# A change to a kernel

A Trainium2 kernel in Tile for eight cores. Each change is traced through the code before it is run; then its result is given, and at the end why.

## The inputs

From the reference program:

~~~python
D_MODEL = 1024
BATCH = 1
SEQ = 512
DEPTH = 2
GRID_W = 64
CTX_LEN = 256
D_MIX = D_MODEL
CONV_W = D_MIX // 4
CONV_GROUPS = 4
CONV_K = 31
GLA_W = D_MIX // 4
GLA_HEADS = 4
GLA_DV = GLA_W // GLA_HEADS
GLA_DK = GLA_DV // 2
GLA_RANK = 16
GLA_GATE_NORM = 16.0
GLA_CHUNK = 64
ATT_W = D_MIX - CONV_W - GLA_W
HEAD_DIM = 64
N_HEADS = ATT_W // HEAD_DIM
N_KV_HEADS = 2
Q_BLOCK = 128
ROPE_BASE = 10000.0
ROT_FREQS = HEAD_DIM // 4
D_FF = 2816
N_MOD = 9
EPS = 1e-6
IN_SIZES = (CONV_W, CONV_W, GLA_HEADS * GLA_DK, GLA_HEADS * GLA_DK, GLA_W, GLA_W,
            GLA_RANK, GLA_RANK, ATT_W, N_KV_HEADS * HEAD_DIM, N_KV_HEADS * HEAD_DIM)
IN_WIDTH = sum(IN_SIZES)
kernel_name = "hymba_style_conv_gla_gqa_macaron_dit"
_drawn_inputs = setup_float32
def setup_float32(seed: int = 0) -> dict:
    key = jax.random.key(0)
    ks = jax.random.split(key, 20)
    nrm = lambda k, shape, s: jax.random.normal(k, shape, jnp.float32) * s
    D = D_MODEL
    return {
        "x": nrm(ks[0], (BATCH, SEQ, D), 1.0),
        "c": nrm(ks[1], (BATCH, D), 1.0),
        "ctx": nrm(ks[2], (BATCH, CTX_LEN, D), 1.0),
        "c_ctx": nrm(ks[3], (D,), 1.0),
        "w_ada": nrm(ks[4], (DEPTH, D, N_MOD * D), 0.5 * D ** -0.5),
        "b_ada": nrm(ks[5], (DEPTH, N_MOD * D), 0.02),
        "g_norm": 1.0 + nrm(ks[6], (DEPTH, 3, D), 0.02),
        "w_ffn_in": nrm(ks[7], (DEPTH, 2, D, 2 * D_FF), D ** -0.5),
        "w_ffn_out": nrm(ks[8], (DEPTH, 2, D_FF, D), D_FF ** -0.5),
        "w_in": nrm(ks[9], (DEPTH, D, IN_WIDTH), D ** -0.5),
        "w_out": nrm(ks[10], (DEPTH, D_MIX, D), D_MIX ** -0.5),
        "w_dw": nrm(ks[11], (DEPTH, CONV_K, CONV_W), CONV_K ** -0.5),
        "b_dw": nrm(ks[12], (DEPTH, CONV_W), 0.02),
        "conv_norm_g": 1.0 + nrm(ks[13], (DEPTH, CONV_W), 0.02),
        "conv_norm_b": nrm(ks[14], (DEPTH, CONV_W), 0.02),
        "w_gla_gate": nrm(ks[15], (DEPTH, 2, GLA_RANK, GLA_HEADS * GLA_DK), GLA_RANK ** -0.5),
        "b_gla_gate": nrm(ks[16], (DEPTH, 2, GLA_HEADS * GLA_DK), 0.1),
        "gla_norm_g": 1.0 + nrm(ks[17], (DEPTH, GLA_HEADS, GLA_DV), 0.02),
        "q_norm_g": 1.0 + nrm(ks[18], (DEPTH, HEAD_DIM), 0.02),
        "k_norm_g": 1.0 + nrm(ks[19], (DEPTH, HEAD_DIM), 0.02),
    }
def setup_float32(seed=0):
    import zlib
    import numpy as np
    out = dict(_drawn_inputs(seed))
    spreads = {}
    factors = {'ctx': 2.811,
     'g_norm': 6.318,
     'b_dw': 43.465,
     'conv_norm_g': 64.0,
     'conv_norm_b': 64.0,
     'b_gla_gate': 8.0,
     'gla_norm_g': 8.0,
     'q_norm_g': 8.0,
     'k_norm_g': 8.0}
    for name, (base, spread) in spreads.items():
        noise = np.random.default_rng([zlib.crc32(name.encode()), seed]).standard_normal(out[name].shape)
        drawn = base * np.exp(spread * noise) if base else spread * noise
        out[name] = __import__('jax').numpy.asarray(drawn.astype(out[name].dtype))
    for name, factor in factors.items():
        out[name] = (out[name] * factor).astype(out[name].dtype)
    return out
def setup_inputs():
    return {k: jnp.asarray(v).astype(jnp.bfloat16) for k, v in setup_float32(0).items()}
~~~

## The kernel

This version passes the check below. Parts that the changes do not touch are left out, as marked.

~~~python
import math
import ml_dtypes
import numpy as np
import concourse.bass as bass
from concourse import mybir
BF = mybir.dt.bfloat16
HF = mybir.dt.float16
F32 = mybir.dt.float32
U8 = mybir.dt.uint8
AL = mybir.AluOpType
AF = mybir.ActivationFunctionType
X = mybir.AxisListType.X
G = [list(range(8))]
EPS = 1e-6
C3 = ("core_a", "core_b", "hbm")
MB = ((0, 128), (128, 128), (256, 96))
def input_shard_spec():
    return {
        "x": (None, None, C3),
        "ctx": (None, None, C3),
        "g_norm": (None, None, C3),
        "w_ffn_out": (None, None, C3, None),
        "w_out": (None, None, C3),
        "w_dw": (None, None, C3),
        "b_dw": (None, C3),
        "conv_norm_g": (None, C3),
        "conv_norm_b": (None, C3),
    }
def _consts():
    c = {}
    eye = np.eye(128, dtype=np.float32)
    rot = np.zeros((128, 128), np.float32)
    for hd in range(2):
        for ax in range(2):
# ... lines 35 to 44 left out
    sin = np.repeat(np.sin(ang)[:, :, None, :], 2, axis=2).reshape(512, 64).T
    cos = np.concatenate([cos, cos], 0)
    sin = np.concatenate([sin, sin], 0)
    c["h"] = np.concatenate([eye, rot, cos, sin], 1).astype(np.float16)
    sel2 = np.zeros((128, 2), np.float32)
    sel2[:64, 0] = 1
    sel2[64:, 1] = 1
    bo4 = np.zeros((128, 4), np.float32)
    for q in range(4):
        bo4[32 * q : 32 * q + 32, q] = 1
    id32 = np.tile(np.eye(32, dtype=np.float32), (4, 1))
    rep = np.zeros((128, 128), np.float32)
    rep[:32] = id32.T
    c["f"] = np.concatenate([eye, sel2, bo4, np.ones((128, 2), np.float32), id32, rep, np.kron(np.eye(2), np.ones((64, 64)))], 1).astype(ml_dtypes.bfloat16)
    selc = np.zeros((8, 128, 8), np.float32)
    for p in range(8):
        for r in range(8):
            if r // 2 == p // 2:
                selc[p, :, r] = 1
    c["selc"] = selc
    j = np.arange(128)[:, None]
    i = np.arange(128)[None, :]
    same = (j // 64) == (i // 64)
    m = np.stack([same & (j <= i), same & (j >= i)], 1)
    c["mask"] = m.astype(np.uint8)
    return c
class Sched:
    def __init__(self):
        self.t = 0.0
        self.dve = 0.0
        self.evt = {}
        self.gens = []
        self.n = 0
    def signal(self, key, lat=0.0):
        self.evt[key] = max(self.t, self.dve if lat < 0 else 0) + abs(lat)
    def spawn(self, gen, prio=1, delay=0.0):
        self.n += 1
        self.gens.append([prio, self.n, self.t + delay, None, gen])
    def ready(self, g):
        if g[3] is None:
            return g[2]
        return max(g[2], self.evt[g[3]]) if g[3] in self.evt else None
    def run(self, rec):
        while self.gens:
            cand = [(self.ready(g), g) for g in self.gens]
            cand = [(r, g) for r, g in cand if r is not None]
            assert cand, [g[3] for g in self.gens]
            now = [g for r, g in cand if r <= self.t]
            if not now:
                self.t = min(r for r, g in cand)
                continue
            g = min(now, key=lambda g: (g[0], g[1]))
            loc = g[4].gi_frame.f_locals if g[4].gi_frame else {}
            name = g[4].gi_code.co_name
            if name == "stream" or len(g) < 6:
                g[5:] = [name + "_".join(str(loc[v]) for v in ("c", "i", "j", "k", "n", "key", "js") if v in loc)]
            rec.label = g[5]
            try:
                r = next(g[4])
            except StopIteration:
                self.gens.remove(g)
                continue
            if isinstance(r, str):
                g[3] = r
                g[2] = self.t
                continue
            pe, dve, lat = r
            g[3] = None
            self.t += pe
            end = self.t
            if dve:
                self.dve = max(self.dve, self.t) + dve
                end = self.dve
            g[2] = end + lat
OFF = {
    "": -518, "stream0": -290, "stream2": 1, "stream0_0_0": 579, "stream1_0_0": -257, "stream2_0_0": -17,
    "ada_gen0_['mod00']_(0, 1)": 209, "ffn0_0_0": 82, "zeros": -701, "act_blockact0000": 299,
    "act_blockact0001": -660, "act_blockact0002": 1188, "ffn1_0_0": 212, "ada_gen0_['gate00']_(2,)": 57,
    "act_blockact1000": -578, "ffn_out0_0_0": -1782, "ada_gen0_['mod01']_(3, 4)": -533, "y_out": 148,
    "act_blockact1001": -451, "act_blockact1002": 1210, "ffn2_0_0": 544, "ffn_res0_0_0": -37,
    "act_blockact2000": 2894, "ffn_out1_0_0": 170, "prep": -239, "stream0_0_1": -13,
    "ada_gen0_['gate01']_(5,)": 642, "act_blockact2001": -2170, "act_blockact2002": -1664, "ffn_out2_0_0": -57,
    "ffn_res1_0_0": 1809, "stream1_0_1": -280, "win0_0": -696, "ffn_res2_0_0": -255, "vgate0_0": -37,
    "qkrope0_0": 270, "glu0_0": 1399, "stream2_0_1": -57, "conv0_256": 276, "win1_0": 1270,
    "ada_gen0_['mod02']_(6, 7)": 243, "ada_gen0_['gate02', 'ada0done']_(8,)": -200, "gla0_256": 182,
    "vgate1_0": 1563, "qkrope1_0": 372, "glu1_0": -454, "att0_0": 265, "win2_0": 370, "vgate2_0": 1978,
    "qkrope2_0": -63, "glu2_0": -1028, "conv0_512": 1600, "ada_gen1_['mod10']_(0, 1)": -435, "wout0_0": 352,
    "att1_0": 233, "att2_0": 2140, "gla0_512": 1689, "stream0_0_2": 24, "ffn0_0_1": 4841, "wout1_0": -574,
    "act_blockact0010": -101, "wout2_0": 25, "act_blockact0011": 4278, "act_blockact0012": 130, "stream1_0_2": 3,
    "stream2_0_2": 137, "ffn_out0_0_1": 395, "ada_gen1_['gate10']_(2,)": -428, "ada_gen1_['mod11']_(3, 4)": 297,
    "ffn1_0_1": 273, "ffn_res0_0_1": 164, "act_blockact1010": -793, "stream0_1_0": -1874,
    "act_blockact1011": -279, "act_blockact1012": 772, "ffn2_0_1": 3124, "ada_gen1_['gate11']_(5,)": -915,
    "ada_gen1_['mod12']_(6, 7)": -54, "ada_gen1_['gate12']_(8,)": -257, "act_blockact2010": 1276,
    "ffn_out1_0_1": 637, "act_blockact2011": 282, "act_blockact2012": -375, "ffn0_1_0": 137, "ffn_res1_0_1": 171,
    "act_blockact0100": 707, "ffn_out2_0_1": -774, "stream1_1_0": -811, "act_blockact0101": 27,
    "act_blockact0102": -308, "ffn_out0_1_0": -68, "ffn_res2_0_1": 1704, "stream2_1_0": 1232, "ffn1_1_0": 1490,
    "ffn_res0_1_0": -16, "act_blockact1100": -125, "act_blockact1101": -613, "act_blockact1102": 185,
    "stream0_1_1": -281, "ffn2_1_0": -6, "ffn_out1_1_0": -83, "act_blockact2100": -1301, "act_blockact2101": 834,
    "act_blockact2102": -769, "win0_1": 113, "ffn_res1_1_0": -16, "vgate0_1": -75, "qkrope0_1": -338,
    "stream1_1_1": -671, "ffn_out2_1_0": 590, "ffn_res2_1_0": 63, "win1_1": 284, "stream2_1_1": -3582,
    "vgate1_1": -1640, "qkrope1_1": 13, "glu1_1": -1441, "win2_1": -802, "vgate2_1": -1400, "qkrope2_1": -255,
    "glu2_1": 4, "conv1_512": -929, "att1_1": -1698, "att2_1": 2998, "gla1_512": -71, "wout1_1": 67,
    "wout2_1": 1283, "stream1_1_2": 449, "stream2_1_2": -369, "ffn1_1_1": -181, "act_blockact1110": -154,
    "act_blockact1111": 32, "act_blockact1112": 458, "ffn2_1_1": -82, "act_blockact2110": -498,
    "ffn_out1_1_1": -230, "act_blockact2111": 1599, "act_blockact2112": 79, "ffn_out2_1_1": 155,
    "ffn_res1_1_1": -26, "ffn_res2_1_1": -72,
}
class Rec:
    LN = 1280
    def __init__(self, nc, P):
        self.nc = nc
        self.ops = []
        self.acc = {}
        self.masks = {}
        self.tag = {}
        self.fixed = {}
    def region(self, ap):
        key = (ap.tensor.name, ap.offset, tuple(map(tuple, ap.ap)))
        if key in self.masks:
            return self.masks[key]
        row = self.rows[ap.tensor.name]
        p0, f0 = divmod(ap.offset, row)
        f0 = int(f0)
        dims = list(ap.ap)
        np_ = dims[0][1]
        m = 1
        for st, n in reversed(dims[1:]):
            if st == 0 or n == 1:
                continue
            if st < 0:
                f0 += st * (n - 1)
                st = -st
            if st == 1 and m == 1:
                m = (1 << n) - 1
                continue
            r = 0
            for k in range(n):
                r |= m << (k * st)
            m = r
        out = (ap.tensor.name, p0, p0 + np_, m << f0)
        self.masks[key] = out
        return out
    rows = {}
    def add(self, eng, fn, outs, ins, dur, lat, kind=None, fixed=None, dma=0.0):
        i = len(self.ops)
        o = dict(label=self.label, i=i, eng=eng, fn=fn, dur=dur, lat=lat, kind=kind, preds={}, succs=[], fixed=fixed, dma=dma)
        o["w"] = [self.region(a) for a in outs]
        o["r"] = [self.region(a) for a in ins]
        for isw, regs in ((False, o["r"]), (True, o["w"])):
            for t, p0, p1, m in regs:
                for j, jw, q0, q1, m2 in self.acc.get(t, ()):
                    if j == i or not (isw or jw):
                        continue
                    if t not in self.psum and (q1 <= p0 or p1 <= q0 or not (m & m2)):
                        continue
                    raw = jw and not isw
                    o["preds"][j] = o["preds"].get(j, False) or raw or (isw and jw)
        for t, p0, p1, m in o["r"]:
            self.acc.setdefault(t, []).append((i, False, p0, p1, m))
        for t, p0, p1, m in o["w"]:
            lst = self.acc.setdefault(t, [])
            if t in self.psum:
                lst[:] = [a for a in lst if not a[1] or a[0] == i]
                lst[:] = [a for a in lst if a[1]]
            lst[:] = [a for a in lst if not (a[2] >= p0 and a[3] <= p1 and (a[4] & ~m) == 0 and a[0] != i)]
            lst.append((i, True, p0, p1, m))
        self.ops.append(o)
        return o
    psum = set()
    label = ""
    def run(self, S, PO, SP, prio=None):
        ops = self.ops
        for o in ops:
            for j in o["preds"]:
                ops[j]["succs"].append(o["i"])
        self.release = {}
        for _ in range(self.passes):
            order, start, fin = self.plan(prio)
            self.release = {
                o["i"]: min((start[k] for k in o["succs"]), default=0.0) - self.ahead
                for o in ops if o["kind"] == "ld" and o["fixed"] is None
            }
        order, start, fin = self.plan(prio)
        self.issue(order, S, PO, SP)
    def plan(self, prio):
# ... lines 230 to 232 left out
        for o in reversed(ops):
            cp[o["i"]] = o["dur"] + o["lat"] + max((cp[k] for k in o["succs"]), default=0.0)
        tiles = {}
        for o in ops:
# ... lines 237 to 257 left out
        def pe_time(o, s_, commit=False):
            k = int((s_ + self.phase) // 3413.3)
            w = cols.get(k - 1, 0) >= 2975
            w2 = w and cols.get(k - 2, 0) >= 2975
            d = max(o["cols"] * (0.513 if w2 else 0.4167 if w else 0.8333), 26 if o["cols"] < 64 else 0)
            if s_ > free["PE"] + 5:
                d += o["mrows"] * (0.4167 if w else 0.8333)
            if commit:
                cols[k] = cols.get(k, 0) + o["cols"] * o["krows"] / 128
            return d
# ... lines 268 to 275 left out
        def ready(o):
            r = 0.0
            for j, hard in o["preds"].items():
                p = ops[j]
                if p["eng"] == o["eng"] and p["eng"] in ("PE",):
                    r = max(r, start[j])
                elif p["eng"] == o["eng"]:
                    r = max(r, fin[j] - p["lat"] + 120 if p["kind"] not in ("x", "ld") else fin[j])
                elif hard:
                    r = max(r, fin[j])
                else:
                    r = max(r, fin[j] - (p["lat"] if p["kind"] not in ("x", "ld") else 0) + 100)
            return r
        banks = [[t for t in {r[0] for r in o["w"] + o["r"]} if t in self.psum] for o in ops]
# ... lines 290 to 295 left out
        while avail:
# ... lines 297 to 300 left out
            for i in avail:
                o = ops[i]
                e = o["eng"]
                if e == "PE" and glue is not None and i != glue:
                    continue
                s_ = max(r0[i], free[e])
                ok = True
                for t in news[i]:
                    if t not in held:
                        tag = self.tag[t][0]
                        f = slots[tag]
                        if not f or nxt[tag] != gen[t]:
                            ok = False
                            break
                        s_ = max(s_, min(f))
                if not ok:
                    continue
                if e in ("DVE", "ACT"):
                    for t in banks[i]:
                        if t in port and port[t][0] != e:
                            s_ = max(s_, port[t][1] + 130)
                if o["kind"] == "ld" and o["fixed"] is None:
                    s_ = max(s_, dma - 1200, self.dma1, self.release.get(i, 0.0))
                elif o["kind"] in ("A", "B") and o["kind"] != table:
                    s_ += self.LN
# ... lines 326 to 329 left out
            assert bye, "no slot"
            best = min(bye.values())
            best = (best[0], best[1], best[2])
            s_, _, i = best
# ... lines 334 to 336 left out
            for t in {w[0] for w in o["w"]}:
                if t in self.tag and t not in held:
                    f = slots[self.tag[t][0]]
                    f.remove(min(f))
                    nxt[self.tag[t][0]] += 1
                    held[t] = 0.0
# ... lines 343 to 363 left out
            if o["kind"] == "x":
                free[e] = s_ + 60
                d0 = max(dma, s_ + 330)
                dma = d0 + o["dma"]
                fin[i] = dma + 480
            elif o["kind"] == "ld":
                if o["fixed"] is not None:
                    fin[i] = o["fixed"]
                else:
                    if gate is not None:
                        free["POOL"] = max(free["POOL"], s_) + 190
                    free[e] = s_ + 380
                    d0 = max(dma, s_ + 1200)
                    dma = d0 + o["dma"]
                    fin[i] = dma + 1000 + o["margin"]
# ... lines 379 to 384 left out
            for t in {r[0] for r in o["w"] + o["r"]}:
                left[t] -= 1
                if t in self.tag:
                    held[t] = max(held[t], fin[i] + 50)
                    if left[t] == 0:
                        slots[self.tag[t][0]].append(held[t])
# ... lines 391 to 395 left out
        assert sum(not isinstance(k, tuple) for k in order) == n
        self.makespan = max(fin)
        self.order = order
        self.start, self.fin = start, fin
        return order, start, fin
    def issue(self, order, S, PO, SP):
        ops = self.ops
        for k in order:
            if isinstance(k, tuple):
                if k[0] == "tab":
                    S.preload_act_table_set("silu_and_others" if k[1] == "A" else "natural_log_exp_and_others")
                elif k[2] is not None:
                    dst, src = ops[k[1]]["ldst"], ops[k[2]]["src"]
                    PO.tensor_scalar(out=first(dst), in0=first(src), scalar1=0.0, scalar2=None, op0=AL.mult)
            else:
                ops[k]["fn"]()
# ... lines 412 to 417 left out
def first(ap):
    while len(ap.shape) > 2:
        ap = ap[:, 0]
    return ap[0:1, 0:1]
class Eng:
    def __init__(self, rec, real, name):
        self.rec, self.real, self.name = rec, real, name
    def __getattr__(self, method):
        real, rec, name = self.real, self.rec, self.name
        def call(*a, **k):
# ... lines 428 to 440 left out
            if method == "matmul":
                f32 = a[1].dtype == F32
                dur, lat = max(26, nfree * 0.513) * (4 if f32 else 1), 198
            elif method == "transpose":
                dur, lat = max(26, nfree * 0.513), 198
            elif name == "ACT":
                nf = nfree
                dur, lat = (51 if ps_in else 95) + nf * 0.833, 140
                f = a[2] if len(a) > 2 else k.get("func")
                if method == "activation":
                    kind = "B" if f in (AF.Ln, AF.Exp) else "A" if f in (AF.Tanh, AF.Silu) else None
            elif name == "POOL":
                lat = 150
# ... lines 454 to 492 left out
def kernel(tc, ins, outs):
# ... lines 494 to 496 left out
    V, S, PE, PO = (
        Eng(rec, e, q) for e, q in ((nc.vector, "DVE"), (nc.scalar, "ACT"), (nc.tensor, "PE"), (nc.gpsimd, "POOL"))
    )
    SP = nc.sync
    SPR = Eng(rec, SP, "SP")
# ... lines 502 to 507 left out
    ET = mybir.EngineType
# ... lines 509 to 512 left out
    ):
        def known(t, shape, tag=None, bufs=1, psum=False):
            r = 1
            for q in shape[1:]:
                r *= q
            n = t[:].tensor.name
            rec.rows[n] = r
            if tag:
                rec.tag[n] = (tag, bufs)
            if psum:
                rec.psum.add(n)
            return t
        def pt(shape, dt, name):
            return known(P.tile(shape, dt, name=name, tag=name), shape)
        def wt(shape, dt, name, bufs=2):
            return known(W.tile(shape, dt, name=name, tag=name, bufs=bufs), shape, name, bufs)
        def wl(shape, dt, name, bufs=1):
            return known(P.tile(shape, dt, name=name, tag=name, bufs=bufs), shape, "P" + name, bufs)
        def ps_(shape, dt, name, bufs):
            return known(PS.tile(shape, dt, name=name, tag=name, bufs=bufs), shape, "PS" + name, bufs, True)
        def psf():
            return ps_([128, 2, 256], F32, "ff", 2)
        def psy():
            return ps_([128, 2, 256], F32, "yy", 2)
        def psm(dt=F32):
            return ps_([128, 512 if dt == F32 else 1024], dt, "mm", 4)
# ... lines 539 to 543 left out
        JS = ((0, 1, 2), (3, 4, 5, 6, 7, 8))
        clock = [2000.0]
        margin = [0.0]
        def load(o, s, eng=None, fixed=None, cost=None):
            if cost is None:
# ... lines 549 to 551 left out
                run = o.ap[-1][1] * (1 if o.ap[-1][0] == 1 else 0)
                nb = max(run, 1) * (4 if o.dtype == F32 else 1 if o.dtype == U8 else 2)
                if o.ap[-1][0] != 1:
                    rows *= o.ap[-1][1]
# ... lines 556 to 564 left out
        def go(lst, eng=None, fixed=False):
            for o, s in lst:
                load(o, s, eng, fixed)
        def alloc_ada(i):
            for h in range(2):
                t = wl([128, 8, len(JS[h]), 128], BF, f"wada{h}")
                for q, jj in enumerate(JS[h]):
                    wada[i, jj] = (t, q)
        def load_ada_ap(i, jj):
            t, q = wada[i, jj]
            return (
                t[:, :, q, :],
                ins["w_ada"][i].rearrange("(k p) c -> p k c", p=128)[:, :, bass.ds(pid * 128 + jj * 1024, 128)],
            )
        def load_ada(i, jj):
            go([load_ada_ap(i, jj)])
        SA = nc.scalar
# ... lines 582 to 593 left out
        def load_w1(i, k):
            t = w1[i, k] = wl([128, 8, 704], BF, "w1", 2)
            src = ins["w_ffn_in"][i, k].rearrange("(k p) c -> p k c", p=128)
            return [
                (t[:, :, 352 * u : 352 * u + 352], src[:, :, bass.ds(pid * 352 + 2816 * u, 352)]) for u in range(2)
            ]
        def load_w2(i, k):
            t = w2[i, k] = wl([128, 3, 1024], BF, "w2", 2)
            src = ins["w_ffn_out"][i, k]
            return [
                (t[:, 0:2, :], src[0:256].rearrange("(b p) c -> p b c", p=128)),
                (t[0:96, 2, :], src[256:352]),
            ]
        def load_wi(i):
            t = wi[i] = wl([128, 8, 480], BF, "wi")
            src = ins["w_in"][i].rearrange("(k p) c -> p k c", p=128)
            lst = []
            for o, n, off in (
                (0, 64, kvh * 64 + 1952), (64, 32, pid * 32 + 768), (96, 32, slice(1280, 1312)),
                (128, 64, pid * 64 + 1312), (192, 64, kvh * 64 + 1824), (256, 32, pid * 32 + 256),
                (288, 32, pid * 32 + 1024), (320, 32, pid * 32), (352, 32, head * 32 + 640),
(384, 32, head * 32 + 640), (416, 32, head * 32 + 512), (448, 32, head * 32 + 512),
            ):
                lst.append((t[:, :, o : o + n], src[:, :, off if isinstance(off, slice) else bass.ds(off, n)]))
            return lst
        def load_wo(i):
            t = wo[i] = wl([128, 8, 128], BF, "wo")
            src = ins["w_out"][i]
            return [
                (t[0:32], src[0:256].rearrange("(r p) c -> p r c", p=32)),
                (t[32:64], src[256:512].rearrange("(r p) c -> p r c", p=32)),
                (t[64:128], src[512:1024].rearrange("(r p) c -> p r c", p=64)),
            ]
        LQ = []
        counts = {}
        def done(key, n):
            counts[key] = counts.get(key, 0) + 1
            if counts[key] == n:
                sch.signal(key)
# ... lines 633 to 675 left out
        def small_loads():
# ... lines 677 to 705 left out
            return lst
        def prep():
            V.memset(rmask[:], 1.0)
            V.memset(rmask[:].rearrange("p (n c) -> p n c", c=64)[:, :, 0:1], 0.0)
# ... lines 710 to 727 left out
            V.tensor_copy(prmf[:], pp[:, 0:8])
            sch.signal("prep")
        scf = pt([128, 8, 2], F32, "scf")
        sct = pt([128, 8, 2], F32, "sct")
# ... lines 732 to 736 left out
        def ada_c():
            tp = psm(BF)
            PE.transpose(tp[:, 0:40], prow[:], identb[0:40, 0:40])
            V.tensor_copy(prow_t[:], tp[:, 0:40])
            V.tensor_scalar(
                out=scf[:], in0=prow_t[:, 0:16].rearrange("p (s k) -> p k s", s=2), scalar1=0.5, scalar2=None, op0=AL.mult
            )
            S.activation(sct[:], scf[:], AF.Tanh)
            V.scalar_tensor_tensor(out=scf[:], in0=sct[:], scalar=1.0, in1=scf[:], op0=AL.add, op1=AL.mult)
            V.tensor_copy(sc4[:, :, 0:2], scf[:])
            V.tensor_tensor(out=sc4[:, :, 2:4], in0=scf[:], in1=sc4[:, :, 0:2], op=AL.subtract)
        def ada(i, js):
# ... lines 749 to 753 left out
            m, g, gt = mod[i], gsc[i], gate[i]
            a, b = min(js), max(js) + 1
            pv = pa[:, 0:36].rearrange("p (j c) -> p j c", c=4)
            V.tensor_copy(m[:, a:b], pv[:, a:b, 0:2])
# ... lines 758 to 800 left out
        rsl = {n: pt([32, n], F32, f"rsl{n}") for n in (256, 512)}
        def zeros():
            yield (0, 0, 0)
            PO.memset(kaug[64:65, :], 1.0)
# ... lines 805 to 818 left out
        ):
            sems = list(cc.sems)
            def bcast(dst, src, **kw):
                s = sems.pop()
                def fn():
                    inc = cc.remote_dma_broadcast_einops(dst, src, remote_sem=s, **kw)
                    cc.wait_inc(s, inc, acquire=[dst])
                big = dst.free_size() if callable(getattr(dst, "free_size", None)) else 0
                rec.add("POOL", fn, [dst], [src], 60, 1800 if big > 200 else 500, "x", dma=1456 if big > 200 else 25)
            def hilo_b(src, n, w, rep):
                hl = wt([128, 2, 256], BF, "hlb")
                sb = src.unsqueeze(2).to_broadcast([n, w, rep])
                hv = hl[0:n, :, 0 : w * rep].rearrange("p h (w r) -> p h w r", r=rep)
                V.tensor_copy(hv[:, 0], sb)
                V.tensor_tensor(out=hv[:, 1], in0=sb, in1=hv[:, 0], op=AL.subtract)
                return hl
# ... lines 835 to 870 left out
            def act_block(a, b, mb, ps, key):
                th = wt([128, 256], F32, "th", bufs=3)
                S.activation(th[0:mb], ps[0:mb, 0, :], AF.Silu)
                yield (0, 0, 600)
                V.scalar_tensor_tensor(
                    out=a[0:mb, b, :], in0=th[0:mb], scalar=2.0**-6, in1=ps[0:mb, 1, :], op0=AL.mult, op1=AL.mult
                )
                pop(th)
                yield (0, 800, 100)
                sch.signal(key)
            def y_out(dst, py, s2):
                yield (0, 0, 100)
                S.copy(dst, py)
            def lock():
                lk[0] += 1
                return f"lk{lk[0] - 1}", f"lk{lk[0]}"
# ... lines 887 to 909 left out
            def ffn_out(c, i, k, a, uid):
# ... lines 911 to 914 left out
                for s2 in range(4):
                    py = psy()
                    for s in range(2):
                        o = 128 * (2 * s2 + s)
                        for b, (_, mb) in enumerate(MB):
                            PE.matmul(
                                py[:, s, :], w2[i, k][0:mb, b, o : o + 128], a[0:mb, b, :], start=b == 0, stop=b == 2
                            )
                    sch.spawn(y_out(ys[:, 2 * s2 : 2 * s2 + 2, :], py[:], s2), prio=0, delay=790)
                    yield (790, 0, 0)
                yield (0, 0, 150)
# ... lines 926 to 942 left out
            def vgate(c, i, A, full):
                vT = wt([128, 256], HF, "vT")
                S.copy(vT[:], A[:, 0, :])
                yield (0, 0, 600)
                tp = psm(HF)
# ... lines 948 to 951 left out
                T = slice(2 * c, 2 * c + 2)
                t3 = tp[:, 0:256].rearrange("p (t f) -> p t f", t=2)
                S.copy(vaug[:, T, :], t3[:, :, 0:64])
                S.copy(vgl[:, T, :], t3[:, :, 64:96])
                V.tensor_copy(vtok2[0:64, T, 0, :], t3[0:64, :, 64:96])
                V.tensor_copy(vtok2[64:128, T, 1, :], t3[64:128, :, 64:96])
                za = wt([64, 256], F32, "za")
                la = wt([64, 256], F32, "la")
                S.activation(za[:], pz[0:64, 0:256], AF.Abs, bias=bgf[:, i : i + 1])
                S.activation(za[:], za[:], AF.Exp, scale=-1.0)
                S.activation(la[:], pz[0:64, 0:256], AF.Relu, scale=-1.0, bias=bgf[:, 2 + i : 3 + i])
                S.activation(za[:], za[:], AF.Ln, bias=1.0)
                yield (300, 250, 2200)
                sch.signal(f"v{c}{i}")
# ... lines 966 to 974 left out
                dcs = wt([64, 4], F32, "dcs")
                S.activation(dcs[0:32], c3[0:32, :, 63], AF.Exp, scale=-1.0 / 16)
                S.activation(dcs[32:64], c3[32:64, :, 0], AF.Exp, scale=-1.0 / 16)
                ep = wt([128, 256], F32, "ep")
                em = wt([64, 256], F32, "em")
                S.activation(em[:], cs[:], AF.Exp, scale=1.0 / 16)
                if full:
                    S.activation(ep[64:128], cs[:], AF.Exp, scale=-1.0 / 16, bias=lnq[64:128])
                n0 = 4 * c
                PO.tensor_copy(
# ... lines 985 to 1009 left out
                kt_ = wt([128, 128], BF, "kt")
                S.copy(kt_[:], tp[:, 0:128])
                yield (150, 1000, 300)
                dp = psm()
# ... lines 1014 to 1025 left out
                dv = dp[0:64, 0:128].rearrange("p (n v) -> p v n", v=32)
                S.copy(dsb[0:32, :, n0 : n0 + 4], dv[0:32])
                S.copy(dsb[32:64, :, hi - 3 : hi + 1][:, :, ::-1], dv[32:64])
                if full:
                    for d in range(2):
# ... lines 1031 to 1036 left out
            def qkrope(c, i, A, full):
# ... lines 1038 to 1041 left out
                S.activation(sq[:], A[:, 1, :], AF.Square)
                S.activation(qg[:], A[:, 1, :], AF.Identity, scale=gqk[:, i : i + 1])
                yield (0, 0, 1000)
                ps = psm()
# ... lines 1046 to 1079 left out
            def glu(c, i, B):
                n = 256 if c == 0 else 512
                lo = 0 if c == 0 else 256 * (c - 1)
                sg = wt([32, 256], F32, "sg")
                S.activation(sg[:], B[0:32, 0, :], AF.Tanh, scale=0.5)
                S.activation(rsl[n][:, lo : lo + 256], B[32:64, 0, :], AF.Silu)
                yield (0, 0, 600)
                u0 = 4 + lo // 4
# ... lines 1088 to 1095 left out
            def win(c, i):
# ... lines 1097 to 1099 left out
                A = psf()
                def proj(dst, o, m):
                    for kt in range(8):
                        PE.matmul(dst, wi[i][:, kt, o : o + m], hT[c][:, kt, :], start=kt == 0, stop=kt == 7)
# ... lines 1104 to 1108 left out
                B = psf()
# ... lines 1110 to 1112 left out
                yield (2100 if full else 1050, 0, 0)
                S.copy(gks[c][:], B[:, 1, :])
                sch.signal(f"gk{c}{i}", 500)
                if full:
# ... lines 1117 to 1142 left out
            def att(c, i):
# ... lines 1144 to 1149 left out
                for q in range(2):
                    m2 = wt([128, 2], F32, "m2")
                    for h0 in range(0, nk * 128, 512):
                        w = min(512, nk * 128 - h0)
                        ps = psm()
                        PE.matmul(
                            ps[:, 0:w], qaug[c][0:64, 128 * q : 128 * q + 128], kaug[0:64, h0 : h0 + w], start=True, stop=True
                        )
                        V.tensor_reduce(out=m2[:, h0 // 512 : h0 // 512 + 1], in_=ps[:, 0:w], axis=X, op=AL.max)
                    if nk == 2:
                        V.tensor_scalar(out=mneg[:, q : q + 1], in0=m2[:, 0:1], scalar1=-1.0, scalar2=None, op0=AL.mult)
                    else:
                        V.tensor_scalar(
                            out=mneg[:, q : q + 1], in0=m2[:, 0:1], scalar1=m2[:, 1:2], scalar2=-1.0, op0=AL.max, op1=AL.mult
                        )
                    yield (70 * nk, 150 * nk + 150, 0)
# ... lines 1166 to 1171 left out
                for k in range(nk // 2):
# ... lines 1173 to 1178 left out
                    S.activation(
                        pT[:, 2 * k : 2 * k + 2, :].rearrange("p a b -> p (a b)"), ps[:], AF.Exp
                    )
                    yield (270, 0, 400)
# ... lines 1183 to 1186 left out
                for q in range(2):
                    for k in range(nk):
                        PE.matmul(
                            rb[:, 256 + q : 257 + q], pT[:, k, 128 * q : 128 * q + 128], onesh[:], start=k == 0, stop=k == nk - 1
                        )
                rc = wt([128, 2], F32, "rc")
                V.reciprocal(rc[:], rb[:, 256:258])
                yield (300, 100, 0)
                po = psm()
                for k in range(nk):
                    PE.matmul(po[64:128, 0:256], vaug[:, k, :], pT[:, k, :], start=k == 0, stop=k == nk - 1)
                yield (135 * nk, 0, 0)
                for t in range(2):
                    PE.matmul(
                        rb[64:128, 128 * t : 128 * t + 128], rc[:, t : t + 1].to_broadcast([128, 64]), identf[:],
                        start=True, stop=True,
                    )
                os_ = wt([128, 256], F32, "os")
                S.copy(os_[64:128], po[64:128, 0:256])
                yield (300, 0, 300)
                V.tensor_tensor(out=mixs[n][64:128, lo : lo + 256], in0=os_[64:128], in1=rb[64:128, 0:256], op=AL.mult)
                yield (0, 350, 0)
                sch.signal(f"att{c}{i}")
            def conv(n, i):
                U = n // 4
                mx = mixs[n]
                for c in (0,) if n == 256 else (1, 2):
                    yield f"c{c}{i}"
                yield "prep"
                pc = psm()
                for b in range(9):
                    PE.matmul(pc[:, 0:U], cw[i][:, b, :], hph[n][:, b : b + U], start=b == 0, stop=b == 8)
                yf = wt([128, 128], F32, "yf")
                yb = wt([128, 2, 128], BF, "yb")
                yield (600, 0, 100)
                S.activation(yf[:, 0:U], pc[:, 0:U], AF.Identity, scale=0.5, bias=prmf[:, i : i + 1])
                S.activation(yb[:, 1, 0:U], yf[:, 0:U], AF.Square)
                S.copy(yb[:, 0, 0:U], yf[:, 0:U])
                yield (0, 0, 900)
                ps = psm()
                for g in range(2):
                    PE.matmul(ps[0:U, 4 * g : 4 * g + 4], yb[:, g, 0:U], bo4, start=True, stop=True)
                V.tensor_copy(mst[U][:], ps[0:U, 0:8])
                bcast(mrv[U][:], mst[U][:], repeat="R p t -> S p R t")
                yield (100, 100, 1200)
                sm = wt([128, 8, 8], F32, "sm")
                V.tensor_tensor(
                    out=sm[0:U], in0=mrv[U][:].rearrange("p r t -> p t r"),
                    in1=selc[0:U].unsqueeze(1).to_broadcast([U, 8, 8]), op=AL.mult,
                )
                bc = wt([128, 8], F32, "bc")
                V.tensor_reduce(out=bc[0:U], in_=sm[0:U], axis=X, op=AL.add)
                V.tensor_scalar(out=bc[0:U], in0=bc[0:U], scalar1=1.0 / 64, scalar2=None, op0=AL.mult)
                m2_ = wt([128, 4], F32, "m2_")
                V.tensor_tensor(out=m2_[0:U], in0=bc[0:U, 0:4], in1=bc[0:U, 0:4], op=AL.mult)
                V.tensor_tensor(out=bc[0:U, 4:8], in0=bc[0:U, 4:8], in1=m2_[0:U], op=AL.subtract)
                V.tensor_scalar(out=bc[0:U, 4:8], in0=bc[0:U, 4:8], scalar1=0.0, scalar2=EPS, op0=AL.max, op1=AL.add)
                PO.tensor_tensor(out=bc[0:U, 4:8], in0=bc[0:U, 4:8], in1=mhalf[0:U, 0:4], op=AL.pow)
                yield (0, 800, 1500)
                hl = hilo_b(bc[0:U], U, 8, 32)
                pb = psm()
                for g in range(2):
                    for q in range(2):
                        PE.matmul(
                            pb[:, g * 128 : g * 128 + U], hl[0:U, q, 128 * g : 128 * g + 128], identb[0:U, 0:U],
                            start=q == 0, stop=q == 1,
                        )
                yield (0, 700, 0)
                V.tensor_tensor(out=yf[:, 0:U], in0=yf[:, 0:U], in1=pb[:, 0:U], op=AL.subtract)
                V.tensor_tensor(out=yf[:, 0:U], in0=yf[:, 0:U], in1=pb[:, 128 : 128 + U], op=AL.mult)
                V.tensor_scalar(
                    out=yf[:, 0:U], in0=yf[:, 0:U], scalar1=prmf[:, 2 + i : 3 + i], scalar2=prmf[:, 4 + i : 5 + i],
                    op0=AL.mult, op1=AL.add,
                )
                yield (0, 700, 0)
                for s in range(4):
                    r = slice(32 * s, 32 * s + 32)
                    S.activation(mx[0:32].rearrange("p (u s) -> p s u", s=4)[:, 3 - s], yf[r, 0:U], AF.Silu)
                yield (0, 0, 900)
                sch.signal(f"conv{n}{i}")
            def gla(n, i):
                chunks = (0,) if n == 256 else (1, 2)
                tiles = range(2) if n == 256 else range(2, 6)
                nt = len(tiles)
                mx = mixs[n]
                for c in chunks:
                    yield f"s{c}{i}"
                yield "prep"
                states(0 if n == 256 else 1, i)
                yield (0, 1300, 100)
                pg = psm()
                for T in tiles:
                    o = 128 * (T - tiles[0])
                    for d in range(2):
                        PE.matmul(pg[0:32, o : o + 128], vgl[:, T, :], at[:, T, d, :], start=d == 0, stop=False)
                    for q in range(2):
                        ch = 2 * T + q
                        PE.matmul(
                            pg[0:32, o + 64 * q : o + 64 * q + 64], sst[:, ch, :], qe[:, 64 * ch : 64 * ch + 64],
                            start=False, stop=q == 1,
                        )
                yield (nt * 250, 0, 100)
                o2 = wt([32, 512], BF, "o2", bufs=1)
                S.activation(o2[:, 0:n], pg[0:32, 0:n], AF.Square)
                og = wt([32, 512], F32, "og", bufs=1)
                V.scalar_tensor_tensor(
                    out=og[:, 0:n], in0=pg[0:32, 0:n], scalar=prmf[0:32, 6 + i : 7 + i], in1=rsl[n][:], op0=AL.mult, op1=AL.mult
                )
                yield (0, 600, 0)
                ps = psm()
                for t in range(nt):
                    PE.matmul(ps[:, t : t + 1], o2[:, 128 * t : 128 * t + 128], onesb[0:32], start=True, stop=True)
                V.tensor_copy(gst[nt][:], ps[:, 0:nt])
                bcast(grv[nt][:], gst[nt][:], repeat="R p t -> S p R t")
                yield (100, 100, 1200)
                sm = wt([128, 4, 8], F32, "gsm")
                V.tensor_tensor(
                    out=sm[:, 0:nt], in0=grv[nt][:].rearrange("p r t -> p t r"),
                    in1=selc[:].unsqueeze(1).to_broadcast([128, nt, 8]), op=AL.mult,
                )
                gv = wt([128, 4], F32, "gv")
                V.tensor_reduce(out=gv[:, 0:nt], in_=sm[:, 0:nt], axis=X, op=AL.add)
                V.tensor_scalar(out=gv[:, 0:nt], in0=gv[:, 0:nt], scalar1=1.0 / 64, scalar2=EPS, op0=AL.mult, op1=AL.add)
                PO.tensor_tensor(out=gv[:, 0:nt], in0=gv[:, 0:nt], in1=mhalf[:, 0:nt], op=AL.pow)
                yield (0, 350, 1300)
                hl = wt([128, 2, 4], BF, "hl4")
                V.tensor_copy(hl[:, 0, 0:nt], gv[:, 0:nt])
                V.tensor_tensor(out=hl[:, 1, 0:nt], in0=gv[:, 0:nt], in1=hl[:, 0, 0:nt], op=AL.subtract)
                pb = psm()
                for t in range(nt):
                    for q in range(2):
                        PE.matmul(
                            pb[0:32, 128 * t : 128 * t + 128], hl[:, q, t : t + 1].to_broadcast([128, 32]), identb,
                            start=q == 0, stop=q == 1,
                        )
                yield (130 * nt, 200, 100)
                for h in range(n // 256):
                    f = slice(256 * h, 256 * h + 256)
                    V.tensor_tensor(out=mx[32:64, f], in0=og[:, f], in1=pb[0:32, f], op=AL.mult)
                yield (0, 700, 0)
                sch.signal(f"gla{n}{i}")
            def wout(c, i):
                n = 256 if c == 0 else 512
                lo = 0 if c == 0 else 256 * (c - 1)
                st = 1 if c == 0 else 0
                yield f"att{c}{i}"
                yield f"conv{n}{i}"
                yield f"gla{n}{i}"
                bcast(mixT[c][:], mixs[n][:, lo : lo + 256], repeat="R p f -> S p R f")
                yield (0, 0, 2300)
                yield f"wo{i}"
                yield f"gate{i}1"
                py = psy()[:].rearrange("p a b -> p (a b)")
# ... lines 1340 to 1391 left out
            def ada_gen(i, js, key, lat=0):
                yield (0, 0, lat)
                ada(i, js)
                yield (300, 600, 0)
                for k in key:
                    sch.signal(k)
            def q_ada(i, js, keys, need=None):
                if need:
                    LQ.append([0, lambda: alloc_ada(i), need, None])
                for jj in js:
                    LQ.append([1460, (lambda jj=jj: [load_ada_ap(i, jj)]), None, None])
                LQ.append([0, lambda: sch.spawn(ada_gen(i, js, keys, 2500), prio=1), None, None])
            def q_load(fn, cost, need=None, key=None):
                LQ.append([cost, fn, need, key])
            q_ada(0, (2,), ["gate00"])
            q_ada(0, (3, 4), ["mod01"])
            sl = small_loads()
            q_load(lambda: sl[0:1], 900)
# ... lines 1410 to 1412 left out
            q_load(lambda: sl[11:], 2200)
            LQ.append([0, lambda: sch.spawn(prep(), prio=1, delay=3000), None, None])
            q_load(lambda: load_wo(0), 1500, None, "wo0")
            q_ada(0, (5,), ["gate01"])
            q_load(lambda: load_w1(0, 1), 4400)
            q_load(lambda: load_w2(0, 1), 2200, None, "w01")
            q_ada(0, (6, 7), ["mod02"])
            q_ada(0, (8,), ["gate02", "ada0done"])
            q_ada(1, (0, 1), ["mod10"], "ada0done")
            q_load(lambda: load_w1(1, 0), 4400, "ffnall00")
            q_load(lambda: load_w2(1, 0), 2200, None, "w10")
            q_ada(1, (2,), ["gate10"])
            q_ada(1, (3, 4), ["mod11"])
            q_ada(1, (5,), ["gate11"])
            q_ada(1, (6, 7), ["mod12"])
            q_ada(1, (8,), ["gate12"])
            q_load(lambda: load_wi(1), 6000, "winall0", "wi1")
            q_load(lambda: load_wo(1), 1500, "woall0", "wo1")
# ... lines 1431 to 1435 left out
            ada_c()
            sch.spawn(ada_gen(0, (0, 1), ["mod00"], 4000), prio=0)
            for c in range(3):
                sch.spawn(stream(c), prio=1, delay=2500)
            sch.spawn(zeros(), prio=1, delay=12000)
            sch.run(rec)
            rec.dma0, rec.dma1 = clock[0], 6300.0
# ... lines 1443 to 1448 left out
~~~

## The check

Each version is built for the chip and then run in the instruction-level simulator with its race detector on. The run must end, and the outputs must be finite and agree with the reference within bounds. A version can fail by a data race, a semaphore race, a deadlock, NaN or inf, wrong values, a read of memory that it has not written, or a refusal by the build. The simulator fills memory that was never written with NaN and refuses most reads of bytes that still belong to an earlier tile. Tile gives a tile its slot at its first write; tiles of one tag take their slots in the order in which the code first writes them, while other ready work may be reordered; a deadlock over slots is found when the kernel is built. The race detector takes semaphore waits and drains, with what follows from them, as order. Queue order serves between TensorE's matmuls and transposes, except in the row-tile case below; on another engine it does not order a compute instruction's write after an earlier compute instruction's read, whatever the distance. It also counts as data races, when nothing orders them, two engines on one PSUM bank and 32-partition quadrant, reads included; two matmuls from different row tiles of one tiling mode into one bank and quadrant; and two Pool instructions in which different Q7 cores both read or both write the same 16 partitions, the cores being counted from each operand's start partition. A wait on an engine's compute instruction covers its earlier compute instructions. Most reads of SBUF or PSUM bytes last written under another tensor's name are refused, padding included.

## Change 1, to the kernel above

~~~diff
--- before.py
+++ after.py
@@ -117,37 +117,37 @@
                 end = self.dve
             g[2] = end + lat
 OFF = {
-    "": -518, "stream0": -290, "stream2": 1, "stream0_0_0": 579, "stream1_0_0": -257, "stream2_0_0": -17,
-    "ada_gen0_['mod00']_(0, 1)": 209, "ffn0_0_0": 82, "zeros": -701, "act_blockact0000": 299,
-    "act_blockact0001": -660, "act_blockact0002": 1188, "ffn1_0_0": 212, "ada_gen0_['gate00']_(2,)": 57,
-    "act_blockact1000": -578, "ffn_out0_0_0": -1782, "ada_gen0_['mod01']_(3, 4)": -533, "y_out": 148,
-    "act_blockact1001": -451, "act_blockact1002": 1210, "ffn2_0_0": 544, "ffn_res0_0_0": -37,
-    "act_blockact2000": 2894, "ffn_out1_0_0": 170, "prep": -239, "stream0_0_1": -13,
-    "ada_gen0_['gate01']_(5,)": 642, "act_blockact2001": -2170, "act_blockact2002": -1664, "ffn_out2_0_0": -57,
-    "ffn_res1_0_0": 1809, "stream1_0_1": -280, "win0_0": -696, "ffn_res2_0_0": -255, "vgate0_0": -37,
-    "qkrope0_0": 270, "glu0_0": 1399, "stream2_0_1": -57, "conv0_256": 276, "win1_0": 1270,
-    "ada_gen0_['mod02']_(6, 7)": 243, "ada_gen0_['gate02', 'ada0done']_(8,)": -200, "gla0_256": 182,
-    "vgate1_0": 1563, "qkrope1_0": 372, "glu1_0": -454, "att0_0": 265, "win2_0": 370, "vgate2_0": 1978,
-    "qkrope2_0": -63, "glu2_0": -1028, "conv0_512": 1600, "ada_gen1_['mod10']_(0, 1)": -435, "wout0_0": 352,
-    "att1_0": 233, "att2_0": 2140, "gla0_512": 1689, "stream0_0_2": 24, "ffn0_0_1": 4841, "wout1_0": -574,
-    "act_blockact0010": -101, "wout2_0": 25, "act_blockact0011": 4278, "act_blockact0012": 130, "stream1_0_2": 3,
-    "stream2_0_2": 137, "ffn_out0_0_1": 395, "ada_gen1_['gate10']_(2,)": -428, "ada_gen1_['mod11']_(3, 4)": 297,
-    "ffn1_0_1": 273, "ffn_res0_0_1": 164, "act_blockact1010": -793, "stream0_1_0": -1874,
-    "act_blockact1011": -279, "act_blockact1012": 772, "ffn2_0_1": 3124, "ada_gen1_['gate11']_(5,)": -915,
-    "ada_gen1_['mod12']_(6, 7)": -54, "ada_gen1_['gate12']_(8,)": -257, "act_blockact2010": 1276,
-    "ffn_out1_0_1": 637, "act_blockact2011": 282, "act_blockact2012": -375, "ffn0_1_0": 137, "ffn_res1_0_1": 171,
-    "act_blockact0100": 707, "ffn_out2_0_1": -774, "stream1_1_0": -811, "act_blockact0101": 27,
-    "act_blockact0102": -308, "ffn_out0_1_0": -68, "ffn_res2_0_1": 1704, "stream2_1_0": 1232, "ffn1_1_0": 1490,
-    "ffn_res0_1_0": -16, "act_blockact1100": -125, "act_blockact1101": -613, "act_blockact1102": 185,
-    "stream0_1_1": -281, "ffn2_1_0": -6, "ffn_out1_1_0": -83, "act_blockact2100": -1301, "act_blockact2101": 834,
-    "act_blockact2102": -769, "win0_1": 113, "ffn_res1_1_0": -16, "vgate0_1": -75, "qkrope0_1": -338,
-    "stream1_1_1": -671, "ffn_out2_1_0": 590, "ffn_res2_1_0": 63, "win1_1": 284, "stream2_1_1": -3582,
-    "vgate1_1": -1640, "qkrope1_1": 13, "glu1_1": -1441, "win2_1": -802, "vgate2_1": -1400, "qkrope2_1": -255,
-    "glu2_1": 4, "conv1_512": -929, "att1_1": -1698, "att2_1": 2998, "gla1_512": -71, "wout1_1": 67,
-    "wout2_1": 1283, "stream1_1_2": 449, "stream2_1_2": -369, "ffn1_1_1": -181, "act_blockact1110": -154,
-    "act_blockact1111": 32, "act_blockact1112": 458, "ffn2_1_1": -82, "act_blockact2110": -498,
-    "ffn_out1_1_1": -230, "act_blockact2111": 1599, "act_blockact2112": 79, "ffn_out2_1_1": 155,
-    "ffn_res1_1_1": -26, "ffn_res2_1_1": -72,
+    "": -3109, "stream0": -333, "stream1": -87, "stream0_0_0": -832, "stream1_0_0": -63, "stream2_0_0": -561,
+    "ada_gen0_['mod00']_(0, 1)": 633, "ffn0_0_0": -390, "zeros": 1794, "act_blockact0000": 254,
+    "act_blockact0001": -2057, "act_blockact0002": 556, "ffn1_0_0": -19, "ada_gen0_['gate00']_(2,)": -407,
+    "act_blockact1000": -1363, "ffn_out0_0_0": -33, "ada_gen0_['mod01']_(3, 4)": 198, "y_out": -229,
+    "act_blockact1001": 548, "act_blockact1002": 118, "ffn2_0_0": 655, "ffn_res0_0_0": -390,
+    "act_blockact2000": 998, "ffn_out1_0_0": -42, "prep": 427, "stream0_0_1": -633,
+    "ada_gen0_['gate01']_(5,)": 2283, "act_blockact2001": 213, "act_blockact2002": -1308, "ffn_out2_0_0": 256,
+    "ffn_res1_0_0": -142, "stream1_0_1": -116, "win0_0": -704, "ffn_res2_0_0": -451, "vgate0_0": -338,
+    "qkrope0_0": -161, "glu0_0": -87, "stream2_0_1": -165, "conv0_256": -60, "win1_0": -77,
+    "ada_gen0_['mod02']_(6, 7)": -351, "ada_gen0_['gate02', 'ada0done']_(8,)": -1061, "gla0_256": -183,
+    "vgate1_0": 109, "qkrope1_0": -128, "glu1_0": -521, "att0_0": -27, "win2_0": -24, "vgate2_0": 757,
+    "qkrope2_0": 367, "glu2_0": -439, "conv0_512": 231, "ada_gen1_['mod10']_(0, 1)": -35, "wout0_0": -309,
+    "att1_0": -127, "att2_0": 536, "gla0_512": -1082, "stream0_0_2": 90, "ffn0_0_1": 1194, "wout1_0": -248,
+    "act_blockact0010": -134, "wout2_0": 572, "act_blockact0011": -326, "act_blockact0012": -632,
+    "stream1_0_2": -241, "stream2_0_2": -105, "ffn_out0_0_1": -82, "ada_gen1_['gate10']_(2,)": 24,
+    "ada_gen1_['mod11']_(3, 4)": 694, "ffn1_0_1": 739, "ffn_res0_0_1": -277, "act_blockact1010": -267,
+    "stream0_1_0": -30, "act_blockact1011": -74, "act_blockact1012": -676, "ffn2_0_1": 1947,
+    "ada_gen1_['gate11']_(5,)": -502, "ada_gen1_['mod12']_(6, 7)": -1079, "ada_gen1_['gate12']_(8,)": 447,
+    "act_blockact2010": 445, "ffn_out1_0_1": 1048, "act_blockact2011": -796, "act_blockact2012": 65,
+    "ffn0_1_0": 1118, "ffn_res1_0_1": 1629, "act_blockact0100": -265, "ffn_out2_0_1": 910, "stream1_1_0": 28,
+    "act_blockact0101": 518, "act_blockact0102": 34, "ffn_out0_1_0": 1254, "ffn_res2_0_1": 43,
+    "stream2_1_0": 1088, "ffn1_1_0": 2524, "ffn_res0_1_0": -630, "act_blockact1100": -136,
+    "act_blockact1101": -121, "act_blockact1102": -436, "stream0_1_1": -4151, "ffn2_1_0": 413,
+    "ffn_out1_1_0": -760, "act_blockact2100": 118, "act_blockact2101": -242, "act_blockact2102": 468,
+    "win0_1": -605, "ffn_res1_1_0": 928, "vgate0_1": -110, "qkrope0_1": 292, "stream1_1_1": -45,
+    "ffn_out2_1_0": 1082, "ffn_res2_1_0": 467, "win1_1": 346, "stream2_1_1": -168, "vgate1_1": -383,
+    "qkrope1_1": -38, "glu1_1": -7, "win2_1": 1299, "vgate2_1": -36, "qkrope2_1": -82, "glu2_1": -187,
+    "conv1_512": -1179, "att1_1": -884, "att2_1": 167, "gla1_512": -670, "wout1_1": 255, "wout2_1": 1443,
+    "stream1_1_2": -156, "stream2_1_2": -865, "ffn1_1_1": -152, "act_blockact1110": 977, "act_blockact1111": -142,
+    "act_blockact1112": -193, "ffn2_1_1": -2930, "act_blockact2110": 861, "ffn_out1_1_1": -166,
+    "act_blockact2111": -609, "act_blockact2112": -722, "ffn_res1_1_1": -861, "ffn_res2_1_1": 936,
 }
 class Rec:
     LN = 1280
@@ -1259,9 +1259,13 @@
                     op0=AL.mult, op1=AL.add,
                 )
                 yield (0, 700, 0)
+                ey = wt([128, 128], F32, "ey")
+                S.activation(ey[:, 0:U], yf[:, 0:U], AF.Exp, scale=-1.0)
+                V.tensor_scalar(out=ey[:, 0:U], in0=ey[:, 0:U], scalar1=1e30, scalar2=1.0, op0=AL.min, op1=AL.add)
+                V.tensor_tensor(out=yf[:, 0:U], in0=yf[:, 0:U], in1=ey[:, 0:U], op=AL.divide)
                 for s in range(4):
                     r = slice(32 * s, 32 * s + 32)
-                    S.activation(mx[0:32].rearrange("p (u s) -> p s u", s=4)[:, 3 - s], yf[r, 0:U], AF.Silu)
+                    S.copy(mx[0:32].rearrange("p (u s) -> p s u", s=4)[:, 3 - s], yf[r, 0:U])
                 yield (0, 0, 900)
                 sch.signal(f"conv{n}{i}")
             def gla(n, i):
~~~

### Trace

1. The hunks.
 - Hunk 1 replaces `OFF`, a table of numeric offsets keyed by generator label. It touches no buffer, bank, semaphore or shape directly; the new values can reorder issue.
 - Hunk 2, in `conv`, adds the tile `ey` (tag "ey", [128,128] F32, two slots), one ScalarE Exp from `yf` into `ey`, one VectorE min/add in place on `ey`, and one VectorE divide of `yf` by `ey` in place. The four per-strip ScalarE Silu writes into `mx[0:32]` become plain copies.

2. Hunk 1: can an offset break a dependence? `add` records regions and fills `preds` at trace time, while `ready` in `plan` builds start times from those predecessors. Slot handling tests `if not f or nxt[tag] != gen[t]`, which keeps the first writes of each tag in generation order. The printed plan also asserts `"no slot"` if nothing can be issued, and that every op is in `order`. The lines that consume `OFF` are not printed. Two old keys, "stream2" and "ffn_out2_1_1", are gone and "stream1" is new; whether a missing key has a default cannot be read here. Both tables omit labels (the old one lacks "stream1"), so partial coverage already exists in the old table. Waits are generated by Tile from the issued accesses, so a reordered issue still carries its waits.

3. Space: `ey` is 128 × 4 = 512 bytes per partition per slot, so 1 KiB for two. The pool total cannot be formed from the printed lines, and the growth is small.

4. Slots of "ey": `wt` passes the same name as tile name and tag, with `bufs=2`, and registers `(tag, bufs)` through `known`. The printed keys show conv runs 0_256, 0_512 and 1_512, so three generations are expected. The first and second take the two slots; the third takes one once its tile's last use has ended. The last reader of `ey` is the divide, which waits for nothing held by a later `ey`. No slot cycle follows.

5. First writes and coverage: for n=256, U=64; for n=512, U=128. The Exp writes `ey[:, 0:U]` on all 128 partitions; the min/add and divide read exactly `[:, 0:U]`. `yf[:, 0:U]` was fully written by the Identity activation and then by the in-place normalisation. No byte beyond U is read in the U=64 case.

6. Ordering of the new chain. ScalarE Exp reads `yf` after VectorE's affine `tensor_scalar`: a cross-engine read after write. The VectorE min/add reads `ey` after ScalarE: again cross-engine. The divide writes `yf`, which the Exp has read; the divide also depends on the min/add, which waits for that Exp. The divide follows the min/add on one engine; the Trainium skill's Vector page warns that the pipeline drain does not make a same-engine read after write safe. Here both accesses use tile access patterns, and Tile tracks these and supplies semaphores. The four copies read `yf` on ScalarE after the divide, another tracked edge. No wait was removed by hand: the old Silu reads had the same edge onto `yf`.

7. Operands. Exp with `scale=-1.0`, SBUF to SBUF fp32: the form already occurs on `za`. `tensor_scalar` with two immediates, min then add, is the usual two-op form. The divide has two SBUF inputs, `yf` and `ey`, both starting at partition 0, so the different-quadrant hazard does not arise. VectorE has hardware divide operations; the Trainium skill names them for reciprocal and does not say whether `tensor_tensor` accepts divide, which leaves some risk of refusal. The copies read strips at partitions 0, 32, 64, 96 and write partitions 0–31 with step 4, the same patterns as the removed Silu instructions.

8. Activation tables. `call` marks `kind = "B" if f in (AF.Ln, AF.Exp)`, and `issue` preloads "natural_log_exp_and_others" for it. That set holds exp, and copies are filler in every set. Removing Silu removes an "A" demand here; `glu` still uses Silu and carries its own kind. No missing-function activation appears.

9. Range. `conv_norm_g` is near 64 and the normalised values per 64-channel group reach about ±3 or more, so `yf` reaches roughly ±200. fp32 exp overflows above about 88, that is where `yf` < -88 (normalised below -1.4), which is common. Question: does infinity spread? `op0=AL.min` with `1e30` turns +inf into 1e30 before anything else reads it, and `op1=AL.add` gives 1e30. The divide then yields about -2e-28, where the true SiLU is practically zero. On the positive side exp underflows to 0, the denominator is 1 and `yf` comes through. Between -88 and -69 the clamp changes only values below 1e-28. No NaN arises: no inf/inf, no 0/0, since the denominator is at least 1.

10. A correction to step 9: infinity does not spread, but `ey` itself holds +inf between the Exp and the min. If the simulator rejects any non-finite instruction output, the failure would be certain on these inputs. The stated requirement is that outputs be finite; a finite check on each intermediate write is not visible. This stays the main doubt.

11. Values. `yf/(1+exp(-yf))` is exactly SiLU. The exp table's error is below 200 ULP, about 2e-5 relative, well below the 16-bit operands used around it. The copies write the same positions `3 - s` as before, and `sch.signal` still follows them.

12. Unprinted parts (`call`, `states`, parts of `plan`) decide nothing further that can be read. Weighing: ordering, slots, coverage, tables and values all close. The riskiest new access is the overflowing Exp into `ey`, closed for later consumers by `scalar1=1e30` with `AL.min`; the remaining risks are a strict finite check on that tile (E) and a refused divide (H). The forecast is a pass, with E the likeliest failure.

Verdict before the run: it passes the check (chance of passing: 60 in 100).

### Result

The version produced NaN or inf.

~~~text
concourse.bass_interp.WorkerFailure: Worker process crashed during simulation: 1 (exit code 1), 2 (exit code 1), 3 (exit code 1), 4 (exit code 1), 5 (exit code 1), 6 (exit code 1), 7 (exit code 1), 8 (exit code 1)
Worker 1 raised bass_rust.NonfiniteError: dt.float32@yf_320_set:[[128, 128], [1, 64]]_acted has 745 nonfinite elements, 9.09423828125%
(The other workers' errors are in this exception's `raised`, and on stderr.)
~~~

## Trying a fix

Step 10 found it. Worker 1's name `yf_320_set:[[128, 128], [1, 64]]_acted` is the Exp result over `yf` at U=64, with 745 of 8192 elements nonfinite, before `AL.min` runs. The clamp must precede the Exp; `yf` itself can stay unclamped for the divide.

~~~diff
--- before.py
+++ after.py
@@ -1261,6 +1261,7 @@
                 yield (0, 700, 0)
                 ey = wt([128, 128], F32, "ey")
-                S.activation(ey[:, 0:U], yf[:, 0:U], AF.Exp, scale=-1.0)
-                V.tensor_scalar(out=ey[:, 0:U], in0=ey[:, 0:U], scalar1=1e30, scalar2=1.0, op0=AL.min, op1=AL.add)
+                V.tensor_scalar(out=ey[:, 0:U], in0=yf[:, 0:U], scalar1=-80.0, scalar2=None, op0=AL.max)
+                S.activation(ey[:, 0:U], ey[:, 0:U], AF.Exp, scale=-1.0)
+                V.tensor_scalar(out=ey[:, 0:U], in0=ey[:, 0:U], scalar1=1.0, scalar2=None, op0=AL.add)
                 V.tensor_tensor(out=yf[:, 0:U], in0=yf[:, 0:U], in1=ey[:, 0:U], op=AL.divide)
                 for s in range(4):
~~~

With `ey` at least -80, the Exp gives at most about 5.5e34, finite in fp32, so the later `AL.min` is not needed. Clamped elements divide to practically zero, as SiLU does. The new VectorE write covers exactly what the Exp reads, in place, and Tile orders both; no space or semaphore is added. What remains is a fault the early stop hid: the `AL.divide`, or the order given by the new `OFF`. Chance of passing: 85 in 100.

The patched version stopped with an error in the simulator.

~~~text
concourse.bass_interp.WorkerFailure: Worker process crashed during simulation: 1 (exit code 1), 2 (exit code 1), 3 (exit code 1), 4 (exit code 1), 8 (exit code 1)
Worker 1 raised NotImplementedError: DVE TensorTensor wait:S[DVE_88]>=189 out=[dt.float32@yf_320_set:[[128, 128], [1, 64]]] in=[dt.float32@yf_320_set:[[128, 128], [1, 64]], dt.float32@ey_388_set:[[128, 128], [1, 64]]] op=AluOpType.divide  update:S[DVE_88]++1 layer=timed_kernel: divide has no VectorE implementation on trn2 (neuron-cc rejects it); use GpSimd
(The other workers' errors are in this exception's `raised`, and on stderr.)
~~~

### A second try, on top of the first

The first fault is gone: worker 1 now runs past the Exp with finite values, and the refusal that it hid shows. The message names the VectorE TensorTensor at U=64 with output `yf_320_set`, inputs `yf_320_set` and `ey_388_set` and `AluOpType.divide`, and states that divide has no VectorE implementation on trn2. That is the change's `V.tensor_tensor(out=yf[:, 0:U], in0=yf[:, 0:U], in1=ey[:, 0:U], op=AL.divide)`. No other printed line uses `AL.divide`. A repair has to form the quotient from supported operations. `att` already uses `V.reciprocal`, and `conv` already multiplies with `AL.mult`, so inverting `ey` in place and multiplying keeps the sigmoid on VectorE. The message's GpSimd alternative is not needed.

~~~diff
--- before.py
+++ after.py
@@ -1264,5 +1264,6 @@
                 S.activation(ey[:, 0:U], ey[:, 0:U], AF.Exp, scale=-1.0)
                 V.tensor_scalar(out=ey[:, 0:U], in0=ey[:, 0:U], scalar1=1.0, scalar2=None, op0=AL.add)
-                V.tensor_tensor(out=yf[:, 0:U], in0=yf[:, 0:U], in1=ey[:, 0:U], op=AL.divide)
+                V.reciprocal(ey[:, 0:U], ey[:, 0:U])
+                V.tensor_tensor(out=yf[:, 0:U], in0=yf[:, 0:U], in1=ey[:, 0:U], op=AL.mult)
                 for s in range(4):
                     r = slice(32 * s, 32 * s + 32)
~~~

Both operations already occur in the kernel. The denominator lies between 1 and about 5.5e34, so its reciprocal stays a normal, finite fp32 number of at least about 1.8e-35, and the product is SiLU up to rounding. Tile orders the in-place accesses to `ey`; no tile is added. Remaining risks are a race or a wrong value later in the run, hidden by both early stops, perhaps from the reordered issue under the new `OFF`. Chance of passing: 87 in 100.

The patched version passed the check.

The run confirms that both repairs together pass: the clamp before the Exp bounds its result, and `V.reciprocal` with `AL.mult` replaces the refused divide. It does not test the new `OFF` alone, and the patched version was not run on a chip. The reciprocal and product cure the refused divide. The clamp before the Exp only quiets the check, since the change's own `AL.min` already took the infinity away before the quotient. The patch adds no order beyond the data's own. It gives up the change's one-instruction quotient and `AL.min`, and treats `yf` below -80 as -80 in the exponential. No other printed place needs mending.

## Why change 1 failed

Two rules decide the case. The check fails an infinite activation result, even if a later line removes it. The second run adds that VectorE has no divide on trn2, so a quotient kept on that engine has to be formed from other operations, such as a reciprocal and a product; the message also offers GpSimd. Before the change the fused Silu gave no exponential as a result of its own and needed no quotient.

On a chip the infinity would become 1e30 at `op0=AL.min` (not run), so only the checker objects to the infinity.

The trace in hindsight. Step 10 went wrong. It found the first fault, "`ey` itself holds +inf between the Exp and the min", then left it as only "the main doubt" because "The stated requirement is that outputs be finite". The check names NaN or inf as a failure in its own right. With step 9's arithmetic, normalised below -1.4 being "common", the overflow was certain on these inputs, and failure should have been the forecast.

Step 12 rightly says that `scalar1=1e30` closes the access only for later consumers. It names both real risks, the strict finite check and the refused divide, yet says that values close and forecasts a pass. Step 7's doubt about the divide was well founded: once the overflow was gone, the simulator refused the instruction. Step 9's numbers hold. The patched version keeps the ordering, slots and coverage of steps 4 to 6 essentially as they were, and passes.

To carry over. When a fused activation is expanded into Exp and arithmetic, bound each intermediate with the given input scales under this check; a clamp must precede the Exp, since one after it leaves the infinite result to be reported. Check too that the engine has each operation of the expansion: trn2's VectorE has no divide, so form a quotient there as a reciprocal and a product.
